# A change to a kernel

A Trainium2 kernel in Tile. Each change is traced through the code before it is run; then its result is given, and at the end why.

## The inputs

From the reference program:

~~~python
D_MODEL = 1024
BATCH = 1
SEQ = 512
DEPTH = 2
N_MIXERS = 2
N_GLA = (DEPTH + 1) // 2
N_MLA = DEPTH // 2
EPS = 1e-6
GLA_HEADS = 4
GLA_DK = D_MODEL // 2 // GLA_HEADS
GLA_DV = D_MODEL // GLA_HEADS
GLA_GATE_RANK = 16
GLA_TAU = 16.0
GLA_CHUNK = 64
MLA_HEADS = 8
MLA_NOPE = 128
MLA_ROPE = 64
MLA_VDIM = 128
MLA_Q_RANK = 384
MLA_KV_RANK = 256
ROPE_THETA = 10000.0
Q_BLOCK = 128
D_FF = -(-8 * D_MODEL // (3 * 256)) * 256
DEPTH_2 = 1
POOL_WIDTH = D_MODEL // 2
POOL_GROUPS = 4
POOL_GROUP_WIDTH = POOL_WIDTH // POOL_GROUPS
POOL_WINDOWS = (2, 4, 8, 16)
CONV_WIDTH = D_MODEL // 2
CONV_KERNEL = 31
N_BRANCHES = 2
IN_WIDTH = POOL_WIDTH + 2 * CONV_WIDTH + N_BRANCHES * D_MODEL
PEER_HEADS = 8
PEER_KEY_DIM = 256
PEER_HALF_DIM = PEER_KEY_DIM // 2
N_KEYS = 128
N_EXPERTS = N_KEYS * N_KEYS
PEER_TOPK_HALF = 16
PEER_TOPK = 16
PEER_CHUNK = 128
N_MOD = 6
_drawn_inputs = setup_inputs
def setup_inputs(seed=0):
    out = dict(first_inputs(seed))
    for name, value in second_inputs(seed + 1).items():
        if name != "x":
            out[name + "_2"] = value
    return out
def setup_inputs(seed=0):
    import zlib
    import numpy as np
    out = dict(_drawn_inputs(seed))
    spreads = {}
    factors = {'norm_mix': 2.87,
     'norm_ffn': 2.754,
     'gla_g_out': 4.477,
     'mla_g_q': 8.0,
     'mla_g_kv': 8.0,
     'final_norm': 2.723,
     'ada_b_2': 5.742,
     'norm1_g_2': 4.989,
     'b_in_2': 34.98,
     'pool_scale_2': 6.468,
     'dw_bias_2': 64.0,
     'conv_ln_g_2': 46.677,
     'conv_ln_b_2': 64.0,
     'norm2_g_2': 19.119}
    for name, (base, spread) in spreads.items():
        noise = np.random.default_rng([zlib.crc32(name.encode()), seed]).standard_normal(out[name].shape)
        drawn = base * np.exp(spread * noise) if base else spread * noise
        out[name] = __import__('jax').numpy.asarray(drawn.astype(out[name].dtype))
    for name, factor in factors.items():
        out[name] = (out[name] * factor).astype(out[name].dtype)
    return out
~~~

## The kernel

This version passes the check below. Parts that the changes do not touch are left out, as marked.

~~~python
from contextlib import ExitStack
from itertools import chain
import numpy as np
import concourse.bass as bass
import concourse.tile as tile
from concourse import mybir
from concourse._compat import with_exitstack
F32 = mybir.dt.float32
F32R = mybir.dt.float32r
I32 = mybir.dt.int32
U32 = mybir.dt.uint32
U8 = mybir.dt.uint8
# ... lines 13 to 16 left out
P = 128
S = 512
D = 1024
KD = 8
NT = 4
# ... lines 22 to 25 left out
HU = UB * P // 2
HS = S // 2
GLA_H = 4
MLA_H = 8
# ... lines 30 to 32 left out
PH = 8
GJ = 8
RAW = 2
AHEAD = 1500
JG = 8
NC1 = 48
NC2 = 52
TS = 16
GTOK = 128
TD = S - GTOK
# ... lines 43 to 51 stand in the diff
ST = (3, 2, 2)
N0 = 3
SPILL = [NA // 2 + (2 * i + 1) * (P // 2 - NA // 2) // (2 * NSP) for i in range(NSP)]
ACT_OB = 2
POOL_LO = ("w_query_2",)
MAGIC = 12582912.0
def _r(a):
    return np.arange(a, a + P)
def _blocks():
    seq = []
    def mat(name, layer, rows, cols):
        for k in range(rows):
            seq.append((name, layer, k, cols))
# ... lines 65 to 69 left out
    for h in range(GLA_H):
        cols += [_r(h * P), _r(512 + h * P)]
    for k in range(KD):
        for c in cols[:M0]:
            seq.append(("gla_w_in", 0, k, c))
    for c in cols[M0:]:
        mat("gla_w_in", 0, KD, c)
    for half in range(2):
        for k in range(KD):
            for c in range(4):
                seq.append(("gla_w_in", 0, k, _r(1024 + half * 512 + c * P)))
        for n in range(4):
            mat("gla_w_in", 0, KD, _r(2048 + (half * 4 + n) * P))
    for n in range(8):
        if n == KD - 2:
            align(2 * KD)
        mat("gla_w_out", 0, KD, _r(n * P))
    def ffn(layer):
        for half in range(2):
            for i in range(half * 11, half * 11 + 11):
                mat("ffn_w_in", layer, KD, _r(i * P))
                mat("ffn_w_in", layer, KD, _r(DFF + i * P))
            for n in range(8):
                if half and n == KD - 2:
                    align(22)
                for k in range(half * 11, half * 11 + 11):
                    seq.append(("ffn_w_out", layer, k, _r(n * P)))
    ffn(0)
    for n in (3, 4, 0, 1, 2):
        mat("mla_w_in", 0, KD, _r(n * P))
# ... lines 100 to 107 stand in the diff
            for c in range(4):
                seq.append(("mla_w_kv_up", 0, k, _r((half * 4 + c) * 256 + P)))
    for j in range(4):
        a = 2 * j * 192 + P + 2 * np.arange(32)
        b = a + 192
# ... lines 113 to 118 stand in the diff
            align(2 * KD)
        mat("mla_w_out", 0, KD, _r(n * P))
    ffn(1)
    for n in range(4, 12):
        mat("w_in_2", 0, KD, _r(n * P))
    for n in range(4):
        mat("w_in_2", 0, KD, _r(n * P))
    for n in range(12, 28):
        mat("w_in_2", 0, KD, _r(n * P))
    for g in range(4):
        seq.append(("pool_w_2", g, 0, _r(0)))
    for n in range(8):
        mat("pool_up_2", 0, 4, _r(n * P))
    for n in range(8):
        mat("conv_out_2", 0, 4, _r(n * P))
    for n in range(8):
        if n == KD - 2:
            align(2 * KD)
        mat("w_out_2", 0, KD, _r(n * P))
    for n in range(16):
        mat("w_query_2", 0, KD, _r(n * P))
# ... lines 140 to 156 left out
C_ID, C_IO, C_CM, C_PR, C_FR, C_SG = 0, 128, 256, 384, 448, 449
NC_ = 450
@with_exitstack
def block_kernel(ctx, tc, x_in, ada0, wst, vec, cst, gmask, smask, pos, ada1, ada2, wgate, keys, ust, uex, vex, out):
    nc = tc.nc
    V, A_, T_, G_, SP = nc.vector, nc.scalar, nc.tensor, nc.gpsimd, nc.sync
    const = ctx.enter_context(tc.tile_pool(name="const", bufs=1))
    keep = ctx.enter_context(tc.tile_pool(name="keep", bufs=1))
    wp = ctx.enter_context(tc.tile_pool(name="wp", bufs=2))
    sm = ctx.enter_context(tc.tile_pool(name="sm", bufs=2))
    ps = ctx.enter_context(tc.tile_pool(name="ps", bufs=1, space=PSUM))
    main = ExitStack()
    mn = main.enter_context(tc.tile_pool(name="mn", bufs=1))
    dr = ctx.enter_context(tc.tile_pool(name="dr", bufs=1, space=DRAM))
    def bank(tag="mm"):
        return ps.tile([P, S], F32, tag=tag, bufs=4, name=tag)
    vt = const.tile([P, VOFF["dw_kernel_2"]], F32, name="vt")
    ct = const.tile([P, NC_], F32, name="ct")
    with tc.high_priority(3 * AHEAD):
        SP.dma_start(vt, vec[:, :VOFF["dw_kernel_2"]])
        SP.dma_start(ct, cst)
    ident = ct[:, C_ID:C_ID + P]
# ... lines 179 to 185 left out
    for i, w in enumerate((256, 384, 512, D)):
# ... lines 187 to 191 left out
    hh = [keep.tile([P, S], F32R, name=f"hh{k}") for k in range(KD)]
    hl = [keep.tile([P, S], F32R, name=f"hl{k}") for k in range(KD)]
    mods = [keep.tile([P, 48], F32, name=f"mod{l}") for l in range(3)]
    sca = keep.tile([P, 48], F32, name="sca")
    state = {"i": 0, "pre": [], "ahead": 0}
    def split(hi, lo, src, eng=None):
        state["split"] = (A_.copy(hi, src), (eng or V).tensor_sub(lo, src, hi.bitcast(F32)))
    def parts(raw, eng=None):
        w = []
        for i in range(2):
            hi = wp.tile([P, HU], F32R, tag="whi", bufs=4, name="whi")
            lo = wp.tile([P, HU], F32R, tag="wlo", bufs=4, name="wlo")
            split(hi, lo, raw[:, i * HU:(i + 1) * HU], eng)
            w.append((hi, lo))
# ... lines 206 to 210 left out
    def blk(name, n=1, eng=None):
        while SEQ[state["i"]][0] == "pad":
            state["i"] += 1
        i = state["i"]
        assert SEQ[i][0] == name, (SEQ[i], name)
        u, o = divmod(i, UB)
        assert o + n <= UB
        if state.get("u") != u:
            with tc.high_priority(state["ahead"]):
                raw = wp.tile([P, UB * P], F32, tag="raw", bufs=RAW, name="raw")
                SP.dma_start(raw, wst[u])
                state["w"] = parts(raw, G_ if name in POOL_LO else eng)
            state["u"] = u
        state["i"] = i + n
        return part(state["w"], o * P, n * P)
# ... lines 226 to 232 stand in the diff
        ws = [[blk(name, eng=G_) for _ in ah] for _ in range(count)]
        pre = [bank() for _ in range(count)]
        for half in range(2):
            cs = halves(half)
            for p, w in zip(pre, ws):
                for k, (wh, wl) in enumerate(w):
                    mm3(p[:, cs], wh, wl, ah[k][:, cs], al[k][:, cs], k == 0, k == len(ah) - 1)
        state["pre"] = pre
    def proj(name, ah, al, tag="mm"):
        if state["pre"]:
            return state["pre"].pop(0)
        p = bank(tag)
        n = len(ah)
        for k in range(n):
            wh, wl = blk(name)
            mm3(p, wh, wl, ah[k], al[k], k == 0, k == n - 1)
        return p
    def silu_c(name, l):
        s = sm.tile([P, KD], F32, name=f"sc{l}", bufs=1)
        A_.activation(s, vc(name, 0, KD), AF.Silu)
        return s
    def ada(l, w, sc, bias, pieces=range(6)):
        for p in pieces:
            acc = mn.tile([P, D], F32, tag="acc", bufs=1, name="acc")
            for k in range(KD):
                raw = mn.tile([P, D], F32, tag="araw", bufs=2, name="araw")
                SP.dma_start(raw, w[k * P:(k + 1) * P, p * D:(p + 1) * D])
                if k == 0:
                    V.tensor_scalar(acc, raw, sc[:, 0:1], None, op0=ALU.mult)
                else:
                    V.scalar_tensor_tensor(acc, raw, sc[:, k:k + 1], acc, op0=ALU.mult, op1=ALU.add)
                yield
            hi = mn.tile([P, D], F32R, tag="araw", bufs=2, name="ahi")
            lo = mn.tile([P, D], F32R, tag="araw", bufs=2, name="alo")
            split(hi, lo, acc, eng=G_)
            yield
            pm = bank("acc")
            for n in range(8):
                for i, a in enumerate((hi, lo)):
                    T_.matmul(pm[:, 2 * n:2 * n + 2], a[:, n * P:(n + 1) * P], ones_r, start=i == 0, stop=i == 1)
            V.tensor_add(mods[l][:, p * 8:(p + 1) * 8], pm[:, 0:16:2], bias[:, p * 8:(p + 1) * 8])
# ... lines 274 to 283 left out
        V.scalar_tensor_tensor(o, sc_, 1.0, g, op0=ALU.add, op1=ALU.mult)
        return o
    def small(name, tag, n, dt=F32):
        return sm.tile([P, NT], dt, tag=f"{name}{tag}", name=name)[:, :n]
# ... lines 288 to 290 left out
        V.tensor_single_scalar(i, v.bitcast(I32), 1, op=ALU.logical_shift_right)
# ... lines 292 to 298 left out
    def colsums(p, col, s, width):
        for c in range(s.shape[-1] // P):
            T_.matmul(p[:, col + c:col + c + 1], s[:, c * P:(c + 1) * P], inv[width], start=True, stop=True)
    def bcast(y):
        n = y.shape[-1]
        p = bank("acc")
        for c in range(n):
            T_.transpose(p[:, c * P:(c + 1) * P], y[:, c:c + 1].to_broadcast([P, P]), ident)
        return p[:, :n * P]
    class Sq:
# ... lines 309 to 311 left out
        def add(self, src, scale=None, half=None):
# ... lines 313 to 315 left out
            kw = {} if scale is None else {"scale": scale}
            state["sq"] = A_.activation(s, src[:, cs], AF.Square, **kw)
# ... lines 318 to 334 left out
        def mean(self, tag, half=None, eps=EPS):
# ... lines 336 to 338 left out
            if self.apart:
                V.reduce_sum(v, p[:, :(self.apart + 1) * NT].rearrange("p (i c) -> p c i", c=NT),
                             axis=mybir.AxisListType.X)
# ... lines 342 to 350 left out
                tt = mn.tile([P, S], F32, tag="tmp", bufs=2, name="tmp")
# ... lines 352 to 373 left out
    def output_norm(name, ah, al, gate, gain, shift, first, count=3):
# ... lines 375 to 384 left out
    with tc.tile_pool(name="st", bufs=1) as st, tc.high_priority(2 * AHEAD):
# ... lines 386 to 390 left out
        last = {}
# ... lines 392 to 420 left out
        def scaled(k):
            xr.append(st.tile([P, S], F32, tag="xr", bufs=3, name="xr"))
            then(V, "tensor_mul", xr[k], x[k], rs0)
        def normed(k):
            m = md[k]
            kw = dict(bias=m[:, 0:1], scale=m[:, 2:3])
# ... lines 427 to 479 left out
    with tc.tile_pool(name="gla", bufs=1) as gp:
        gm = gp.tile([P, 8, P], U8, name="gm")
        gi = mn.tile([P, 8, P], I32, tag="acc", bufs=1, name="gi")
        SP.dma_start(gi, gmask)
        G_.tensor_copy(gm, gi)
        smk = gp.tile([P, S], F32, tag="at", bufs=4, name="smk")
        SP.dma_start(smk, smask)
        wg = gp.tile([16, S], F32, tag="kn", bufs=3, name="wg")
# ... lines 488 to 498 left out
        glr = gp.tile([16, S], F32, tag="kn", bufs=3, name="glr")
# ... lines 500 to 508 left out
                m = gp.tile([P, S], F32, tag="vn", bufs=8, name="mz")
# ... lines 510 to 521 left out
        def intra(b, q, k):
            b4 = b.rearrange("p (c i) -> p c i", c=NT)
            last = b4[:, :, P - 1:P]
            qx = gp.tile([P, S], F32, tag="qi", bufs=3, name="qi")
# ... lines 526 to 533 left out
            a = gp.tile([P, S], F32, tag="at", bufs=4, name="at")
            G_.memset(a, 0.0)
            a4 = a.rearrange("p (c i) -> p c i", c=NT)
            for li, s in enumerate(LEVELS + (0,)):
                if li == KXL:
# ... lines 539 to 541 left out
                    kn = gp.tile([P, S], F32, tag="kn", bufs=3, name="kn")
# ... lines 543 to 570 left out
        def output(h, vn, sr, a, qx, kn, el):
            st = None
            po = [bank("acc"), bank("acc")]
# ... lines 574 to 602 left out
        def values():
            pv = [bank("mm") for _ in range(NT)]
            for k in range(KD):
                wh, wl = blk("gla_w_in", 4)
                for c in range(NT):
                    s = slice(c * P, (c + 1) * P)
                    T_.matmul(pv[c], hh[k][:, s], wh, start=k == 0, stop=False)
                    T_.matmul(pv[c], hl[k][:, s], wh, start=False, stop=False)
                    T_.matmul(pv[c], hh[k][:, s], wl, start=False, stop=k == KD - 1)
            out_ = []
            for c in range(NT):
                v_ = gp.tile([P, S], F32, tag="vn", bufs=8, name="vn")
                A_.copy(v_, pv[c])
                out_.append(v_)
            return out_
        qk, ins, vn, sr, og = {}, {}, {}, {}, []
        bs, n = gates()
        for what in GLA_ORDER.split():
            kind, h = what[0], int(what[1])
            if kind == "q":
                qk[h] = [first.pop(0) if first else qk_tile(i) for i in range(2)]
                step(3)
            elif kind == "i":
                ins[h] = intra(bs[h], *qk[h])
            elif kind == "v":
                vn[h] = values()
            elif kind == "r":
                p = proj("gla_w_in", hh, hl)
# ... lines 631 to 633 left out
            else:
                if h == 2:
                    for i, o in enumerate(og):
                        split(hh[i], hl[i], o)
                    og = []
                og += output(h, vn[h // 2], [sr[2 * h], sr[2 * h + 1]], *ins[h])
        rest()
        for i, o in enumerate(og):
            split(hh[4 + i], hl[4 + i], o)
        output_norm("gla_w_out", hh, hl, mods[0][:, 16:24], gains(0, 1, vc("norm_ffn", 0, KD)),
                    mods[0][:, 24:32], "ffn_w_in")
    def ffn(l, sqs, norm, first):
        gate = mods[l][:, 40:48]
        with tc.tile_pool(name=f"ffn{l}", bufs=1) as fp:
            for half in range(2):
                fh, fl = [], []
                for i in range(11):
                    p = proj("ffn_w_in", hh, hl)
                    s = fp.tile([P, S], F32, tag="s", bufs=2, name="s")
                    A_.activation(s, p, AF.Silu)
                    p = proj("ffn_w_in", hh, hl)
# ... lines 655 to 657 left out
                    split(a, c, s)
                    fh.append(a)
                    fl.append(c)
                    step(3)
                for n in range(KD - 2 * half):
                    residual(n, proj("ffn_w_out", fh, fl), gate)
                    if half:
                        for sq, scale in sqs:
                            sq.pool = sq.pool or fp
                            sq.add(x[n], scale=scale and scale(n))
            rest()
            tail("ffn_w_out", fh, fl, gate, sqs, norm)
            ahead(first, hh, hl)
    side["g"] = chain(ada(0, ada1[0], sc0, vc("ada_b", 0, 48), [5]), ada(1, ada1[1], sc0, vc("ada_b", 48, 48)))
    sq0 = Sq(mn, "a", KD, D)
# ... lines 673 to 676 left out
    def rope(mp):
        posi = mp.tile([P, S], I32, tag="m5", name="posi")
        SP.dma_start(posi, pos.to_broadcast([P, S]))
        ang = mp.tile([P, S], F32, tag="m6", name="ang")
        V.tensor_copy(ang, posi)
        V.tensor_scalar(ang, ang, ct[:, C_FR:C_FR + 1], None, op0=ALU.mult)
        cosT = mp.tile([P, S], F32, name="cosT")
        sinT = mp.tile([P, S], F32, name="sinT")
        tp = 2.0 * np.pi
        parts = []
        r_ = tp
        for _ in range(5):
            m, ex = np.frexp(r_)
            c_ = float(np.ldexp(np.round(m * 2048) / 2048, int(ex))) if r_ else 0.0
            parts.append(c_)
            r_ -= c_
        tq = mp.tile([P, S], F32, tag="m7", name="tq")
# ... lines 694 to 700 stand in the diff
        V.scalar_tensor_tensor(ang, tw, -parts[0], ang, op0=ALU.mult, op1=ALU.add)
        for i in range(1, 5):
            V.scalar_tensor_tensor(ang, tq, -parts[i], ang, op0=ALU.mult, op1=ALU.add)
            V.scalar_tensor_tensor(ang, tw, -parts[i], ang, op0=ALU.mult, op1=ALU.add)
        PI = 3.1415925
        V.tensor_scalar(ang, ang, PI, -PI, op0=ALU.min, op1=ALU.max)
        A_.activation(sinT, ang, AF.Sin)
        V.tensor_scalar(sinT, sinT, ct[:, C_SG:C_SG + 1], None, op0=ALU.mult)
        V.tensor_scalar(tw, ang, float(np.pi / 2), None, op0=ALU.add)
        V.tensor_scalar(tq, tw, float(np.pi), -tp, op0=ALU.is_gt, op1=ALU.mult)
        V.tensor_add(tw, tw, tq)
        V.tensor_scalar(tw, tw, PI, -PI, op0=ALU.min, op1=ALU.max)
        A_.activation(cosT, tw, AF.Sin)
        return cosT, sinT
    with tc.tile_pool(name="mla", bufs=1) as mp:
        cq = {}
        ch, cl = {}, {}
        def latent(ns, width):
            sq = Sq(mn, "a", len(ns), width)
            for n in ns:
                p = proj("mla_w_in", hh, hl)
                c = mp.tile([P, S], F32, tag=f"m{n}", name="cq")
                A_.copy(c, p)
                sq.add(c)
                cq[n] = c
            return sq
        def latent_norm(ns, sq, gname, tag):
# ... lines 728 to 736 stand in the diff
        sqq = latent((0, 1, 2), 384)
        with tc.issue_after(state["norm"].ins), tc.issue_after(last.ins):
            cosT, sinT = rope(mp)
# ... lines 740 to 759 stand in the diff
            for k in range(2):
                wh, wl = blk("mla_w_kv_up", 4)
                for c in range(NT):
                    s = slice(c * P, (c + 1) * P)
                    T_.matmul(pv[c], ckh[k][:, s], wh, start=k == 0, stop=False)
                    T_.matmul(pv[c], ckl[k][:, s], wh, start=False, stop=False)
                    T_.matmul(pv[c], ckh[k][:, s], wl, start=False, stop=k == 1)
            for c in range(NT):
# ... lines 768 to 813 stand in the diff
    sq1, sg1 = Sq(mn, "a", KD, D), Sq(None, "b", KD, D)
    m1s = []
    def norm_both(half):
        m2 = sg1.mean("o", half, 0.0)
        m1 = sq1.mean("n", half)
        V.scalar_tensor_tensor(m2, m1, EPS, m2, op0=ALU.mult, op1=ALU.add)
        r2 = rsqrt(m2, "o")
        g = sca[:, 4 * KD:5 * KD]
        if half == 0:
            gains(2, 0, vc("norm1_g_2", 0, KD))
            V.tensor_mul(g, g, vc("final_norm", 0, KD))
        modulated(bcast(r2), g, mods[2][:, 0:KD], half)
        m1s.append(m1)
# ... lines 827 to 832 left out
    with tc.tile_pool(name="b2", bufs=1) as bp:
        PADC = TAPS - 1
# ... lines 835 to 837 left out
        for n in range(4):
            p = proj("w_in_2", hh, hl)
            t = bp.tile([P, PADC + S], F32, tag=f"glu{n}", name="glu")
            V.memset(t[:, :PADC], 0.0)
            A_.activation(t[:, PADC:], p, AF.Identity, bias=vc("b_in_2", 4 + n))
            glu.append(t)
        yc = []
        for n in range(4):
            p = proj("w_in_2", hh, hl)
            t = mn.tile([P, S], F32, tag="tmp", bufs=2, name="tmp")
            A_.activation(t, p, AF.Sigmoid, bias=vc("b_in_2", 8 + n))
# ... lines 849 to 861 left out
        def conv3():
            for j in range(TAPS):
                a, w = tap(3, j)
                if j == 0:
                    A_.activation(yc[3], a, AF.Identity, scale=w, bias=vc("dw_bias_2", 3))
                else:
                    t = bp.tile([P, S], F32, tag="ct", bufs=4, name="ct")
                    A_.activation(t, a, AF.Copy, scale=w)
                    G_.tensor_add(yc[3], yc[3], t)
# ... lines 871 to 873 left out
        for g in range(4):
            p = proj("w_in_2", hh, hl)
            step(4)
            w = WINDOWS[g]
            pt = bp.tile([P, 16 + S], F32, tag="pp", bufs=2, name="pp")
            G_.memset(pt[:, :16], 0.0)
            A_.activation(pt[:, 16:], p, AF.Identity, bias=vc("b_in_2", g))
            cur, sh = pt, 1
            while sh < w:
                nx = bp.tile([P, 16 + S], F32, tag="pq", bufs=2, name="pq")
                G_.memset(nx[:, :16], 0.0)
                G_.tensor_add(nx[:, 16:], cur[:, 16:], cur[:, 16 - sh:16 + S - sh])
                cur, sh = nx, sh * 2
            mean = bp.tile([P, S], F32, tag="pm", bufs=1, name="pm")
            V.scalar_tensor_tensor(mean, cur[:, 16:], 1.0 / w, pt[:, 16:], op0=ALU.mult, op1=ALU.subtract)
            e = sm.tile([P, 16], F32, tag="e16", name="e16")
            V.tensor_mul(e, cur[:, 16:32], ct[:, C_PR + 16 * g:C_PR + 16 * g + 16])
            V.tensor_sub(mean[:, :16], e, pt[:, 16:32])
            a = bp.tile([P, S], F32R, name=f"ph{g}")
            c = bp.tile([P, S], F32R, name=f"pl{g}")
            split(a, c, mean)
            ph_.append(a)
            pl_.append(c)
        sg, g3 = [], conv3()
        for n in range(16):
            p = proj("w_in_2", hh, hl)
            t = bp.tile([P, S], F32, name=f"sg{n}")
            last = A_.activation(t, p, AF.Sigmoid, bias=vc("b_in_2", 12 + n))
# ... lines 902 to 908 left out
        for g in range(4):
            p = bank("mm")
            wh, wl = blk("pool_w_2")
            mm3(p, wh, wl, ph_[g], pl_[g], True, True)
            t = mn.tile([P, S], F32, tag="tmp", bufs=2, name="tmp")
# ... lines 914 to 927 left out
        for n in range(4):
            V.scalar_tensor_tensor(yc[n], yc[n], vc("conv_ln_g_2", n), rs, op0=ALU.mult, op1=ALU.mult)
            t = mn.tile([P, S], F32, tag="tmp", bufs=2, name="tmp")
            A_.activation(t, yc[n], AF.Sigmoid, bias=vc("conv_ln_b_2", n))
            V.scalar_tensor_tensor(yc[n], yc[n], vc("conv_ln_b_2", n), t, op0=ALU.add, op1=ALU.mult)
            ch_.append(bp.tile([P, PADC + S], F32R, tag=f"glu{n}", name="ch")[:, :S])
            cl_.append(bp.tile([P, 16 + S], F32R, tag=("pp", "pq")[n // 2], bufs=2, name="cl")[:, :S])
# ... lines 935 to 946 left out
    with tc.tile_pool(name="peer", bufs=1) as pp:
# ... lines 948 to 957 left out
                raw = wp.tile([P, 2048], F32, tag="raw", bufs=RAW, name="raw")
                SP.dma_start(raw.rearrange("p (j d) -> p j d", j=4) if rearr else raw, src)
                return parts(raw, eng)
        def up(j2, eng=None, spill=None):
# ... lines 962 to 973 left out
        def back(j2, spill):
            for jj in range(2):
                a = pp.tile([P, TD], F32, tag="a", bufs=NA, name="a")
                SP.dma_start(a, spilled[spill + jj])
                acts[2 * j2 + jj] = a
        with tc.tile_pool(name="sel", bufs=1) as sp:
            cho = {}
            def select(c, h, q1, q2):
                if c not in cho:
                    cho[c] = (sp.tile([P, PH, 2, 16], F32, tag="vv", bufs=3, name="vv"),
                              sp.tile([P, PH, 2, 16], U32, tag="ii", bufs=3, name="ii"),
                              sp.tile([P, PH, 16], F32, tag="top", bufs=3, name="top"),
                              sp.tile([P, PH, 16], U32, tag="po", bufs=3, name="po"))
                vv, ii, top, po = cho[c]
                p = bank("acc")
                for half, q in enumerate((q1, q2)):
                    T_.matmul(p[:, half * P:(half + 1) * P], q, ky[:, half, :], start=True, stop=True)
# ... lines 991 to 1000 left out
                G_.tensor_add(cd[:, :NC1].rearrange("p (a b) -> p a b", b=16),
                             vv[:, h, 0, :3, None].to_broadcast([P, 3, 16]),
                             vv[:, h, 1, None, :].to_broadcast([P, 3, 16]))
                G_.tensor_add(cd[:, NC1:].rearrange("p (a b) -> p a b", b=4),
                             vv[:, h, 0, 3:, None].to_broadcast([P, 13, 4]),
                             vv[:, h, 1, None, :4].to_broadcast([P, 13, 4]))
                tv, ti = top[:, h, :], po[:, h, :]
# ... lines 1008 to 1013 left out
            def choose(c):
                vv, ii, top, po = cho.pop(c)
                g = sp.tile([P, PH, 16], F32, tag="g", bufs=1, name="g")
                V.tensor_sub(g, top, top[:, :, 0:1].to_broadcast([P, PH, 16]))
                A_.activation(g, g, AF.Exp)
                sx = sm.tile([P, PH], F32, tag="sx", name="sx")
                V.reduce_sum(sx, g, axis=mybir.AxisListType.X)
                V.reciprocal(sx, sx)
                V.tensor_mul(g, g, sx[:, :, None].to_broadcast([P, PH, 16]))
                If = sp.tile([P, PH, 2, 16], F32, tag="if", bufs=1, name="if_")
                G_.tensor_copy(If, ii)
                fl = []
                for op, by in ((ALU.logical_shift_right, 4), (ALU.logical_shift_right, 2),
                               (ALU.bitwise_and, 12), (ALU.bitwise_and, 3)):
                    du = sp.tile([P, PH, 16], U32, tag="du", bufs=2, name="du")
                    V.tensor_single_scalar(du, po, by, op=op)
                    df = sp.tile([P, PH, 16], F32, tag=f"df{len(fl)}", bufs=1, name="df")
                    A_.copy(df, du)
                    fl.append(df)
# ... lines 1033 to 1040 left out
                res = [g]
                for half, df in enumerate((s4, b12)):
                    e = sp.tile([P, PH, 16], F32, tag=f"ix{half}", bufs=1, name="e")
                    for h0 in range(0, PH, 2):
                        hs = slice(h0, h0 + 2)
                        eq = sp.tile([P, 2, 16, 16], F32, tag="eq", bufs=2, name="eq")
                        V.tensor_tensor(out=eq, in0=df[:, hs, :, None].to_broadcast([P, 2, 16, 16]),
                                        in1=iota[:, None, None, 0:16].to_broadcast([P, 2, 16, 16]),
                                        op=ALU.is_equal)
                        G_.tensor_mul(eq, eq, If[:, hs, half, None, :].to_broadcast([P, 2, 16, 16]))
                        V.reduce_sum(e[:, hs], eq, axis=mybir.AxisListType.X)
                    res.append(e)
                return [r.rearrange("p h k -> p (h k)") for r in res]
            todo = list(enumerate(SPILL))
            def fill(n):
                for _ in range(min(n, len(todo))):
                    i, j2 = todo.pop(0)
# ... lines 1058 to 1068 stand in the diff
                A_.mul(nit, p[:, 2 * P:3 * P], -1.0)
                io4 = iota[:, None, :].to_broadcast([P, 4, P])
                rows = IT[1][:, c0:c0 + P]
                dg = sp.tile([P, 2, P], F32, tag="dg", bufs=1, name="dg")
                V.tensor_scalar(dg[:, 0], rows, -7.5, 1.0 / 16, op0=ALU.add, op1=ALU.mult)
                V.tensor_scalar(dg[:, 0], dg[:, 0], MAGIC, None, op0=ALU.add)
                V.tensor_scalar(dg[:, 0], dg[:, 0], MAGIC, None, op0=ALU.subtract)
                V.scalar_tensor_tensor(dg[:, 1], dg[:, 0], -16.0, rows, op0=ALU.mult, op1=ALU.add)
                for s in range(c0 // TS, (c0 + P) // TS):
                    if s % 4 == 0:
                        hs = slice(s * TS - c0, s * TS - c0 + 64)
# ... lines 1080 to 1087 left out
                    for t4 in range(TS // 4):
# ... lines 1089 to 1091 left out
                        ts = slice(t0 % 64, t0 % 64 + 4)
                        (G_ if t4 else V).tensor_mul(
# ... lines 1094 to 1099 left out
                        else:
                            for t in range(4):
                                A_.activation(ob[:, t], iota, AF.Abs, bias=nit[:, t0 - c0 + t:t0 - c0 + t + 1])
                            A_.activation(ob, ob, AF.Relu, bias=1.0, scale=-1.0)
                        p = bank("acc")
                        for t in range(4):
                            T_.matmul(p[:, t * P:(t + 1) * P], ob[:, t, :], oa[:, t, :], start=True, stop=True)
                        A_.copy(st[:, :, t4 * 4:t4 * 4 + 4].rearrange("p j t -> p t j"),
# ... lines 1108 to 1111 left out
            for h in range(PH):
                qq, ql = [], []
                for half in range(2):
                    p = proj("w_query_2", hh, hl)
                    t = sp.tile([P, 3 * P], F32, tag="q", bufs=4, name="q")
                    A_.copy(t, p[:, P:])
                    l = sp.tile([P, P], F32, name=f"ql{h}_{half}")
                    A_.copy(l, p[:, 0:P])
                    qq.append(t)
                    ql.append(l)
                for c in range(1, NT):
                    cs = slice((c - 1) * P, c * P)
                    select(c, h, qq[0][:, cs], qq[1][:, cs])
                late.append(ql)
            for c in range(1, NT):
                matrices(c)
            for h in range(PH):
                select(0, h, late[h][0], late[h][1])
            if GTOK:
                res = choose(0)
                V.tensor_copy(gates, res[0])
                V.scalar_tensor_tensor(eidx, res[1], 128.0, res[2], op0=ALU.mult, op1=ALU.add)
            else:
                matrices(0)
# ... lines 1136 to 1145 stand in the diff
                        t = ep.tile([P, P], F32, tag="hs", bufs=2, name="hs")
                        V.tensor_add(t, hh[k][:, :P].bitcast(F32), hl[k][:, :P].bitcast(F32))
                        T_.transpose(p[:, (k % 4) * P:(k % 4 + 1) * P], t, ident)
                        if k % 4 == 3:
                            A_.copy(hn[:, (k - 3) * P:(k + 1) * P], p)
                y = ep.tile([P, D], F32, name="y")
                act = ep.tile([P, P], F32, name="act")
                for i in range(2 * P):
                    n = i % P
                    r = ep.tile([P, D], F32, tag="rows", bufs=NROW, name="rows")
                    G_.indirect_dma_start(out=r, out_offset=None, in_=uex if i < P else vex,
                                          in_offset=bass.IndirectOffsetOnAxis(ap=eidx[:, n:n + 1], axis=0))
                    if i < P:
                        V.scalar_tensor_tensor(r, r, 1.0, hn, op0=ALU.mult, op1=ALU.mult,
                                               accum_out=act[:, n:n + 1])
# ... lines 1161 to 1168 left out
                for k in range(KD):
                    if k % 4 == 0:
                        p = bank("mm")
                    T_.transpose(p[:, (k % 4) * P:(k % 4 + 1) * P], y[:, k * P:(k + 1) * P], ident)
# ... lines 1173 to 1191 left out
            for g in range(P // GJ):
                Wh, Wl = [], []
                for j in range(g * GJ, (g + 1) * GJ):
# ... lines 1195 to 1200 left out
                    wl = ep.tile([P, TD], F32R, tag="wl_", bufs=GJ, name="wl_")
                    split(wh, wl, acts[j])
                    Wh.append(wh)
                    Wl.append(wl)
                for half in range(2):
                    acc = [bank("acc") for _ in range(4)]
                    for j4 in range(GJ // 4):
# ... lines 1208 to 1210 left out
                        for j in range(4):
                            for dd in range(4):
                                o = j * 512 + dd * P
                                i = j4 * 4 + j
                                mm3(acc[dd][:, :TD], *part(v, o, P), Wh[i], Wl[i],
                                    i == 0, i == GJ - 1)
                    for dd in range(4):
                        n = half * 4 + dd
                        last = V.scalar_tensor_tensor(x[n][:, GTOK:], acc[dd][:, :TD], mods[2][:, 40 + n:41 + n],
                                                      x[n][:, GTOK:], op0=ALU.mult, op1=ALU.add)
                    ups(GJ // 4)
                    with tc.issue_after(last.ins):
# ... lines 1223 to 1254 left out
def _constants():
# ... lines 1256 to 1265 left out
    for n, s in enumerate(LEVELS):
        lo, up = (i // s) % 2 == 0, (i // s) % 2 == 1
        gm[:, n] = lo[:, None] & up[None, :] & ((i // (2 * s))[:, None] == (i // (2 * s))[None, :])
    gm[:, 7] = np.eye(P)
    sm = np.ones((P, S), np.float32)
    sm[:, ::P] = 0.0
    return c, gm, sm
def kernel(**inputs):
# ... lines 1274 to 1298 left out
    args = [nc.dram_tensor(k, v.shape, mybir.dt.from_np(v.dtype), kind="ExternalInput").ap()
            for k, v in arrays.items()]
    args.append(nc.dram_tensor("out_0_dram", (D, S), F32, kind="ExternalOutput").ap())
# ... lines 1302 to 1306 left out
~~~

## The check

Each version is built for the chip and then run in the instruction-level simulator with its race detector on. The run must end, and the outputs must be finite and agree with the reference within bounds. A version can fail by a data race, a semaphore race, a deadlock, NaN or inf, wrong values, a read of memory that it has not written, or a refusal by the build. The simulator fills memory that was never written with NaN and refuses most reads of bytes that still belong to an earlier tile. Tile gives a tile its slot at its first write; tiles of one tag take their slots in the order in which the code first writes them, while other ready work may be reordered; a deadlock over slots is found when the kernel is built. The race detector takes semaphore waits and drains, with what follows from them, as order. Queue order serves between TensorE's matmuls and transposes, except in the row-tile case below; on another engine it does not order a compute instruction's write after an earlier compute instruction's read, whatever the distance. It also counts as data races, when nothing orders them, two engines on one PSUM bank and 32-partition quadrant, reads included; two matmuls from different row tiles of one tiling mode into one bank and quadrant; and two Pool instructions in which different Q7 cores both read or both write the same 16 partitions, the cores being counted from each operand's start partition. A wait on an engine's compute instruction covers its earlier compute instructions. Most reads of SBUF or PSUM bytes last written under another tensor's name are refused, padding included.

## Change 1, to the kernel above

~~~diff
--- before.py
+++ after.py
@@ -43,9 +43,10 @@
 NA = 16
 NROW = 7
 NSP = 12
-FILL = 2
+FILL = (3, 2, 2)
 FIRST = 16
 M0 = 6
+HNU = 4
 GLA_ORDER = "q0 q1 i0 q2 i1 q3 i2 v0 r0 r1 i3 r2 r3 o0 o1 v1 r4 r5 r6 r7 o2 o3"
 RECT = 32
 KXL = 1
@@ -100,8 +101,6 @@
     e = 640 + 2 * np.arange(32)
     mat("mla_w_in", 0, KD, np.concatenate([e, e + 1, e, e + 1]))
     mat("mla_w_in", 0, KD, np.concatenate([e + 1, e, e + 1, e]))
-    for h in range(MLA_H):
-        mat("mla_w_kv_up", 0, 2, _r(h * 256))
     seq.extend([("pad",)] * ((-len(seq)) % 4))
     for half in range(2):
         for k in range(2):
@@ -113,6 +112,7 @@
         mat("mla_w_q_up", 0, 3, np.concatenate([a, a + 1, b, b + 1]))
         mat("mla_w_q_up", 0, 3, np.concatenate([a + 1, a, b + 1, b]))
         for h in (2 * j, 2 * j + 1):
+            mat("mla_w_kv_up", 0, 2, _r(h * 256))
             mat("mla_w_q_up", 0, 3, _r(h * 192))
     for n in range(8):
         if n == KD - 2:
@@ -226,7 +226,7 @@
     def mm3(out_, wh, wl, ah, al, first, last):
         T_.matmul(out_, wh, ah, start=first, stop=False)
         T_.matmul(out_, wh, al, start=False, stop=False)
-        T_.matmul(out_, wl, ah, start=False, stop=last)
+        state["mm"] = T_.matmul(out_, wl, ah, start=False, stop=last)
     def halves(half):
         return slice(0, S) if half is None else slice(half * HS, (half + 1) * HS)
     def ahead(name, ah, al, count=3):
@@ -694,7 +694,7 @@
         V.tensor_scalar(tq, ang, 1.0 / (tp * 2048), MAGIC, op0=ALU.mult, op1=ALU.add)
         V.tensor_scalar(tq, tq, MAGIC, 2048.0, op0=ALU.subtract, op1=ALU.mult)
         V.scalar_tensor_tensor(ang, tq, -parts[0], ang, op0=ALU.mult, op1=ALU.add)
-        tw = mp.tile([P, S], F32, tag="pr", bufs=4, name="tw")
+        tw = mp.tile([P, S], F32, tag="qn0", bufs=2, name="tw")
         V.scalar_tensor_tensor(sinT, tq, -parts[1], ang, op0=ALU.mult, op1=ALU.add)
         V.tensor_scalar(tw, sinT, 1.0 / tp, MAGIC, op0=ALU.mult, op1=ALU.add)
         V.tensor_scalar(tw, tw, MAGIC, None, op0=ALU.subtract)
@@ -728,9 +728,8 @@
             rs = bcast(sq.rsqrt(tag))
             for i, n in enumerate(ns):
                 V.scalar_tensor_tensor(cq[n], cq[n], vc(gname, i), rs, op0=ALU.mult, op1=ALU.mult)
-                kw = {"tag": "pT", "bufs": 4} if n > 2 else {}
-                ch[n] = mp.tile([P, S], F32R, name=f"ch{n}", **kw)
-                cl[n] = mp.tile([P, S], F32R, name=f"cl{n}", **kw)
+                ch[n] = mp.tile([P, S], F32R, name=f"ch{n}")
+                cl[n] = mp.tile([P, S], F32R, name=f"cl{n}")
                 split(ch[n], cl[n], cq[n])
         skv = latent((3, 4), 256)
         last = state["sq"]
@@ -740,20 +739,16 @@
         latent_norm((3, 4), skv, "mla_g_kv", "o")
         ckh, ckl = [ch[3], ch[4]], [cl[3], cl[4]]
         pa = proj("mla_w_in", hh, hl)
-        kr = mp.tile([P, S], F32, name="kr")
+        kr = mp.tile([P, S], F32, tag="qr", bufs=1, name="kr")
         V.tensor_mul(kr, pa, cosT)
         pb = proj("mla_w_in", hh, hl)
         t = mn.tile([P, S], F32, tag="tmp", bufs=2, name="tmp")
         V.tensor_mul(t, pb, sinT)
         V.tensor_add(kr, kr, t)
+        krh, krl = [mp.tile([P, S], F32R, name=f"kr{i}") for i in range(2)]
+        split(krh, krl, kr)
         latent_norm((0, 1, 2), sqq, "mla_g_q", "n")
         cqh, cql = [ch[n] for n in range(3)], [cl[n] for n in range(3)]
-        kn = []
-        for h in range(MLA_H):
-            p = proj("mla_w_kv_up", ckh, ckl)
-            t = mp.tile([P, S], F32, tag=f"m{h}", name="kn")
-            A_.copy(t, p)
-            kn.append(t)
         vn = [mp.tile([P, 1024], F32, name=f"mv{c}") for c in range(NT)]
         for half in range(2):
             pv = [bank("acc") for _ in range(NT)]
@@ -768,46 +763,72 @@
                 A_.copy(vn[c][:, half * 512:(half + 1) * 512], pv[c])
         scale = 192.0 ** -0.5
         cm = ct[:, C_CM:C_CM + P]
-        for j in range(4):
-            pa = proj("mla_w_q_up", cqh, cql)
-            qr = mp.tile([P, S], F32, tag="qr", bufs=2, name="qr")
-            V.tensor_mul(qr, pa, cosT)
-            pb = proj("mla_w_q_up", cqh, cql)
-            t = mn.tile([P, S], F32, tag="tmp", bufs=2, name="tmp")
-            V.tensor_mul(t, pb, sinT)
-            V.tensor_add(qr, qr, t)
-            for hj in range(2):
-                h = 2 * j + hj
-                p = proj("mla_w_q_up", cqh, cql)
-                qn = mp.tile([P, S], F32, tag="qn", bufs=2, name="qn")
-                A_.copy(qn, p)
-                rr = slice(hj * 64, hj * 64 + 64)
-                po = bank("acc")
-                for qb in range(NT):
-                    n = (qb + 1) * P
-                    qs = slice(qb * P, (qb + 1) * P)
-                    sc = bank("mm")
-                    T_.matmul(sc[:, :n], qn[:, qs], kn[h][:, :n], start=True, stop=False)
-                    T_.matmul(sc[:, :n], qr[rr, qs], kr[rr, :n], start=False, stop=True)
-                    V.tensor_add(sc[:, qs], sc[:, qs], cm)
-                    mx = sm.tile([P, 4], F32, tag="mx", bufs=4, name="mx")
-                    V.reduce_max(mx[:, 0:1], sc[:, :n], axis=mybir.AxisListType.X)
-                    V.tensor_scalar(mx[:, 1:2], mx[:, 0:1], -scale, None, op0=ALU.mult)
-                    pr = mp.tile([P, S], F32, tag="pr", bufs=4, name="pr")
-                    A_.activation(pr[:, :n], sc[:, :n], AF.Exp, bias=mx[:, 1:2], scale=scale,
-                                  accum_out=mx[:, 2:3])
-                    V.reciprocal(mx[:, 3:4], mx[:, 2:3])
-                    V.tensor_scalar(pr[:, :n], pr[:, :n], mx[:, 3:4], None, op0=ALU.mult)
-                    pt = bank("acc")
-                    for kb in range(qb + 1):
-                        T_.transpose(pt[:, kb * P:(kb + 1) * P], pr[:, kb * P:(kb + 1) * P], ident)
-                    pT = mp.tile([P, S], F32, tag="pT", bufs=4, name="pT")
-                    V.tensor_copy(pT[:, :n], pt[:, :n])
-                    for kb in range(qb + 1):
-                        T_.matmul(po[:, qs], vn[kb][:, h * P:(h + 1) * P], pT[:, kb * P:(kb + 1) * P],
-                                  start=kb == 0, stop=kb == qb)
-                A_.copy(hh[h], po)
-                V.tensor_sub(hl[h], po, hh[h].bitcast(F32))
+        qrot, kq = {}, {}
+        def queries(h):
+            if h % 2 == 0:
+                pa = proj("mla_w_q_up", cqh, cql)
+                qr = mp.tile([P, S], F32, tag="qr", bufs=1, name="qr")
+                V.tensor_mul(qr, pa, cosT)
+                pb = proj("mla_w_q_up", cqh, cql)
+                t = mn.tile([P, S], F32, tag="tmp", bufs=2, name="tmp")
+                V.tensor_mul(t, pb, sinT)
+                V.tensor_add(qr, qr, t)
+                for i in range(2):
+                    t = mp.tile([P, S], F32R, tag=f"m{4 + (h + i) % 4}", name="qs")
+                    hi, lo = slice(i * 64, i * 64 + 64), slice(64 - i * 64, 128 - i * 64)
+                    A_.copy(t[hi], qr[hi])
+                    G_.tensor_sub(t[lo], qr[hi], t[hi].bitcast(F32))
+                    qrot[h + i] = t
+            kn = [mp.tile([P, S], F32R, tag=f"m{2 * i + h % 2}", name="kn") for i in range(2)]
+            split(*kn, proj("mla_w_kv_up", ckh, ckl))
+            qn = [mp.tile([P, S], F32R, tag=f"qn{i}", bufs=2, name="qn") for i in range(2)]
+            split(*qn, proj("mla_w_q_up", cqh, cql))
+            kq[h] = kn, qn
+        def weigh(h):
+            kn, qn = kq.pop(h)
+            qx = qrot.pop(h)
+            rr = slice(h % 2 * 64, h % 2 * 64 + 64)
+            prs = []
+            for qb in range(NT):
+                n = (qb + 1) * P
+                qs = slice(qb * P, (qb + 1) * P)
+                sc = bank("mm")
+                T_.matmul(sc[:, :n], qn[0][:, qs], kn[0][:, :n], start=True, stop=False)
+                T_.matmul(sc[:, :n], qx[:, qs], krh[:, :n], start=False, stop=False)
+                T_.matmul(sc[:, :n], qx[rr, qs], krl[rr, :n], start=False, stop=False)
+                T_.matmul(sc[:, :n], qn[1][:, qs], kn[0][:, :n], start=False, stop=False)
+                T_.matmul(sc[:, :n], qn[0][:, qs], kn[1][:, :n], start=False, stop=True)
+                V.tensor_add(sc[:, qs], sc[:, qs], cm)
+                mx = sm.tile([P, 4], F32, tag="mx", bufs=4, name="mx")
+                V.reduce_max(mx[:, 0:1], sc[:, :n], axis=mybir.AxisListType.X)
+                V.tensor_scalar(mx[:, 1:2], mx[:, 0:1], -scale, None, op0=ALU.mult)
+                pr = mp.tile([P, n], F32, tag=f"pr{qb}", bufs=1, name="pr")
+                A_.activation(pr, sc[:, :n], AF.Exp, bias=mx[:, 1:2], scale=scale, accum_out=mx[:, 2:3])
+                V.reciprocal(mx[:, 3:4], mx[:, 2:3])
+                V.tensor_scalar(pr, pr, mx[:, 3:4], None, op0=ALU.mult)
+                prs.append(pr)
+            return prs
+        def attend(h, prs):
+            po = bank("acc")
+            for qb, pr in enumerate(prs):
+                n = (qb + 1) * P
+                qs = slice(qb * P, (qb + 1) * P)
+                pt = bank("acc")
+                for kb in range(qb + 1):
+                    T_.transpose(pt[:, kb * P:(kb + 1) * P], pr[:, kb * P:(kb + 1) * P], ident)
+                pT = mp.tile([P, n], F32, tag=f"pT{qb}", bufs=1, name="pT")
+                V.tensor_copy(pT, pt[:, :n])
+                for kb in range(qb + 1):
+                    T_.matmul(po[:, qs], vn[kb][:, h * P:(h + 1) * P], pT[:, kb * P:(kb + 1) * P],
+                              start=kb == 0, stop=kb == qb)
+            A_.copy(hh[h], po)
+            V.tensor_sub(hl[h], po, hh[h].bitcast(F32))
+        queries(0)
+        for h in range(MLA_H):
+            prs = weigh(h)
+            if h + 1 < MLA_H:
+                queries(h + 1)
+            attend(h, prs)
         output_norm("mla_w_out", hh, hl, mods[1][:, 16:24], gains(1, 1, vc("norm_ffn", KD, KD)),
                     mods[1][:, 24:32], "ffn_w_in")
     side["g"] = ada(2, ada2, silu_c("c_2", 1), vc("ada_b_2", 0, 48))
@@ -1058,11 +1079,12 @@
                     up(j2, spill=2 * i)
             def matrices(c):
                 res = choose(c)
-                fill(FILL)
+                fill(FILL[c - 1])
                 c0 = c * P - GTOK
                 p = bank("acc")
-                for i in range(3):
-                    T_.transpose(p[:, i * P:(i + 1) * P], res[i], ident)
+                with tc.issue_after(state["mm"].ins):
+                    for i in range(3):
+                        T_.transpose(p[:, i * P:(i + 1) * P], res[i], ident)
                 for i in range(3):
                     A_.copy(IT[i][:, c0:c0 + P], p[:, i * P:(i + 1) * P])
                 nit = sp.tile([P, P], F32, tag="nit", bufs=1, name="nit")
@@ -1136,10 +1158,12 @@
             fill(NSP)
             for j2 in range(NA // 2):
                 up(j2, eng=V)
+                if j2 == HNU:
+                    mark = state["mm"]
         with tc.tile_pool(name="exp", bufs=1) as ep:
             def gathered():
                 hn = ep.tile([P, D], F32, name="hn")
-                with tc.high_priority(2 * AHEAD):
+                with tc.high_priority(2 * AHEAD), tc.issue_after(mark.ins):
                     for k in range(KD):
                         if k % 4 == 0:
                             p = bank("acc")
~~~

### Trace

1. Hunks in order.
- Constants: FILL becomes a tuple, HNU = 4 is new.
- SEQ: the eight kn matrices of `mla_w_kv_up` move from before the pad to just before each head's `mla_w_q_up`.
- `mm3` keeps its last matmul in `state["mm"]`.
- `rope`: `tw` moves from tag `pr` to `qn0`, bufs=2.
- `latent_norm`: `ch3`, `ch4`, `cl3`, `cl4` get slots of their own.
- `kr` moves to tag `qr`, bufs=1; new tiles `kr0`, `kr1`; the kn loop goes.
- Attention becomes `queries`, `weigh`, `attend`; tags m0 to m7, qn0, qn1, pr0 to pr3, pT0 to pT3, banks `mm` and `acc`.
- `matrices`: `FILL[c - 1]`, and transposes under `issue_after`.
- `mark`, and an `issue_after` in `gathered`.

2. Does the weight stream still match the reads? In `_blocks`, group j gives two rotary matrices of 3 blocks, then for each of two heads 2 kv_up blocks and 3 q_up blocks. `queries(h)` at h=0 reads q_up, q_up, kv_up, q_up; h=1 reads kv_up, q_up; h=6 again starts with the rotary pair; h=7 is the last. `ckh` has 2 tiles and `cqh` has 3, matching the counts. The value reads `blk("mla_w_kv_up", 4)` come right after the pad to a multiple of 4. `raw` is 2048 wide, so UB = 16, and aligned fours never cross a unit. Calls run `queries(h + 1)` in rising h, so the assertion in `blk` holds. The later `align` recounts from len(seq), as far as its use shows. Closed.

3. Is the score the same sum? `kr` has 128 rows from the columns `[e, e + 1, e, e + 1]`, two copies of 64. For even h, t[0:64] is the rounded query and t[64:128] is `qr[0:64] - t[0:64]`. `qx` against `krh` over 128 rows gives (hi + lo)·krh. `qx[rr]` against `krl[rr]` adds hi·krl, since rr = 0:64 holds hi. For odd h, hi = 64:128, lo = 0:64, rr = 64:128: consistent. The nope part is q0k0 + q1k0 + q0k1. Only lo·lo products are dropped, as `mm3` drops them everywhere. Values hold.

4. Are the operands legal? `A_.copy(t[hi], qr[hi])` covers 64 partitions at 0 or 64, all SBUF. `G_.tensor_sub(t[lo], qr[hi], t[hi].bitcast(F32))` has both inputs at one start and its output at the other 64-partition start; nothing lies in PSUM. The existing `split(..., eng=G_)` already has Pool write F32R. The K=64 matmul takes both operands at the same start, 0 or 64, and the Trainium skill on TensorE puts row tiles at 32-aligned starts tied to the operands' start partition. It names no bar on float32r there. No refusal is visible.

5. Do the shifted Pool operands make a Q7 race? For i=0 the output at 64 is written by cores 0 to 3; for i=1 the output at 0 is too. The two go to different tiles. Which Pool accesses touch the same bytes through another core? Tag m4 is written at h=0 with i=0 and again at h=4 with i=0: same starts. m5 always has i=1. kn in m0 to m3 is split on V, and the m5 to m7 tiles of `rope` are V's, a DMA's and ACT's. The reads of `qr` are 0:64 and 64:128, disjoint. Pool reads t[hi] and writes t[lo], disjoint. For memory of an earlier pool, ACT's write of t[hi] comes first and waits for the slot's release; the Pool write then waits for ACT through t[hi]. Later reuse follows the matmuls that read `qx`, which waited on Pool. On shared bytes there is no race; whether Pool writes of other tiles reach the same 16 partitions through other cores is left open.

6. Is every byte of qs written before `qx[:, qs]` is read? hi by ACT and lo by Pool make 128 partitions, 512 columns, under the one tile. `krh`, `krl` are written whole by `split`. `pr` is [P, n] and the Exp writes all of it; `pT` is [P, n] and one V copy writes all; for qb=2, n=384, and the transposes fill the same 384 columns of `pt`. Closed.

7. Slots and deadlock. First writes on m0: cq[0], kn(0), kn(2)... ; m2: cq[2], lo of kn(0), lo of kn(2). cq's last reads are in `latent_norm`, earlier. kn(1) takes m1 and m3 while `weigh(0)` reads m0 and m2; kn(2) comes after `weigh(1)` in the code, so `weigh(0)` is past. Rotary: h=0 takes m4, m5; `queries(2)`, after `weigh(1)`, takes m6, m7; `queries(4)` takes m4, m5 after `weigh(3)`; h=6 takes m6, m7 after `weigh(5)`. `qr` has one slot: kr, then four qr, each fully read by ACT and Pool earlier in the code than the next write. `tw` leaves qn0 before the first qn. pr0 to pr3 are held from `weigh(h)` through `attend(h)`, and `weigh(h + 1)` follows. No writer waits on a later reader.

8. Banks. `weigh` takes four `mm` tiles, each freed after its Exp; `queries` takes `mm` one or two at a time. `attend` takes `po` and four `pt` on four `acc` banks: `pt` of qb=3 needs the bank of `pt` qb=0, which V's copy frees. `po`'s first write follows `pt` of qb=0 and waits for none of the later ones. No cycle.

9. Row tiles. In one `sc` group a 128-row matmul, another, then a 64-row one, then two 128-row ones. Are there two row tiles of one mode in one bank? Within a head rr is fixed, so only one 64-row tile occurs. Heads h and h+1 use the other tile, but a reused `sc` bank is first read by V and ACT, and its new writer waits for those. The full-array matmuls are another tiling mode. The removed code mixed a 128-row and a 64-row matmul in the same bank, and the change adds only full ones before and after the 64-row one, in program order; the Trainium skill states that matmuls start and complete in order. Only the group's first matmul has start=True. Closed.

10. Space. Old `mla`: kr 2, m 16, qr 4, qn 4, pr 8, pT 8 (with ch3/4 inside), ch/cl 12, mv 16, cos/sin 4: 74 KiB. New: qr 2, m 16, kr0/kr1 4, qn0/qn1 8, pr 5, pT 5, ch/cl 20, mv 16, cos/sin 4: 80 KiB, up 6. The limit cannot be formed from the printed lines, but `b2`, opened beside the same long-lived pools, shows sg 32, ph/pl 16, ct 8, glu over 8, pp and pq over 8, pm 2: above 74 KiB with tiles left out, likely `yc`. An overflow is not shown.

11. `FILL[c - 1]`: c runs 1, 2, 3, so indices 0 to 2; 3+2+2 = 7 of 12, and `fill(NSP)` takes the rest. `state["mm"]` exists since the first `mm3`, and is an instruction earlier in the code than the transposes. Their bank `p` is requested after the banks of `up`. An edge backwards in code order cannot close a cycle here as long as no writer waits for a slot on a later access of the tile that holds it.

12. `mark` is set at j2 == 4 of range(8), so it is bound before `gathered` runs. The body of `up` is left out, but `state["mm"]` is an earlier matmul either way. The edge touches only TensorE instructions; `hn`'s first writes on `acc` already follow the `up` banks in the code. It delays, and removes no wait.

13. Forecast: no fault is found. The riskiest new access is the shifted Pool write `G_.tensor_sub(t[lo], ...)`; the tag `m{4 + (h + i) % 4}` keeps the same start for every `qs` tile of a slot. Remaining doubt lies in the 6 KiB growth and the 64-row float32r matmul. The version should pass.

Verdict before the run: it passes the check (chance of passing: 77 in 100).

### Result

The version passed the check.

## Why change 1 passed

A near version deadlocked:

~~~text
DeadlockException: Deadlock detected!
Tile araw_7703 (needed by I-7704, InstDMACopy from kernel.py::259) is waiting for a slot of tag 'araw' (without tag= or offset=, a tile's tag is its name) of pool 'mn' (bufs=2); all of that tag's slots are held by ahi_7613, alo_7614.
Tile pT_5867 (needed by I-5868, InstTensorCopy from kernel.py::813) is waiting for a slot of tag 'pT' (without tag= or offset=, a tile's tag is its name) of pool 'mla' (bufs=4); all of that tag's slots are held by ch3_5591, ch4_5596, cl3_5592, cl4_5597.
[cut]
~~~

From that version to this one (the hunks that bear on the fault; 2 others are left out):

~~~diff
--- before.py
+++ after.py
@@ -729,7 +729,6 @@
             for i, n in enumerate(ns):
                 V.scalar_tensor_tensor(cq[n], cq[n], vc(gname, i), rs, op0=ALU.mult, op1=ALU.mult)
-                kw = {"tag": "pT", "bufs": 4} if n > 2 else {}
-                ch[n] = mp.tile([P, S], F32R, name=f"ch{n}", **kw)
-                cl[n] = mp.tile([P, S], F32R, name=f"cl{n}", **kw)
+                ch[n] = mp.tile([P, S], F32R, name=f"ch{n}")
+                cl[n] = mp.tile([P, S], F32R, name=f"cl{n}")
                 split(ch[n], cl[n], cq[n])
         skv = latent((3, 4), 256)
@@ -765,56 +764,70 @@
         scale = 192.0 ** -0.5
         cm = ct[:, C_CM:C_CM + P]
-        for j in range(4):
-            pa = proj("mla_w_q_up", cqh, cql)
-            qr = mp.tile([P, S], F32, tag="qr", bufs=2, name="qr")
-            V.tensor_mul(qr, pa, cosT)
-            pb = proj("mla_w_q_up", cqh, cql)
-            t = mn.tile([P, S], F32, tag="tmp", bufs=2, name="tmp")
-            V.tensor_mul(t, pb, sinT)
-            V.tensor_add(qr, qr, t)
-            qs_ = []
-            for hj in range(2):
-                t = mp.tile([P, S], F32R, tag=f"m{4 + (2 * j + hj) % 4}", name="qs")
-                hi, lo = slice(hj * 64, hj * 64 + 64), slice(64 - hj * 64, 128 - hj * 64)
-                A_.copy(t[hi], qr[hi])
-                G_.tensor_sub(t[lo], qr[hi], t[hi].bitcast(F32))
-                qs_.append(t)
-            for hj in range(2):
-                h = 2 * j + hj
-                kn = [mp.tile([P, S], F32R, tag=f"m{2 * i + h % 2}", name="kn") for i in range(2)]
-                split(*kn, proj("mla_w_kv_up", ckh, ckl))
-                qn = [mp.tile([P, S], F32R, tag=f"qn{i}", bufs=2, name="qn") for i in range(2)]
-                split(*qn, proj("mla_w_q_up", cqh, cql))
-                rr = slice(hj * 64, hj * 64 + 64)
-                qx = qs_[hj]
-                po = bank("acc")
-                for qb in range(NT):
-                    n = (qb + 1) * P
-                    qs = slice(qb * P, (qb + 1) * P)
-                    sc = bank("mm")
-                    T_.matmul(sc[:, :n], qn[0][:, qs], kn[0][:, :n], start=True, stop=False)
-                    T_.matmul(sc[:, :n], qx[:, qs], krh[:, :n], start=False, stop=False)
-                    T_.matmul(sc[:, :n], qx[rr, qs], krl[rr, :n], start=False, stop=False)
-                    T_.matmul(sc[:, :n], qn[1][:, qs], kn[0][:, :n], start=False, stop=False)
-                    T_.matmul(sc[:, :n], qn[0][:, qs], kn[1][:, :n], start=False, stop=True)
-                    V.tensor_add(sc[:, qs], sc[:, qs], cm)
-                    mx = sm.tile([P, 4], F32, tag="mx", bufs=4, name="mx")
-                    V.reduce_max(mx[:, 0:1], sc[:, :n], axis=mybir.AxisListType.X)
-                    V.tensor_scalar(mx[:, 1:2], mx[:, 0:1], -scale, None, op0=ALU.mult)
-                    pr = mp.tile([P, S], F32, tag="pr", bufs=4, name="pr")
-                    A_.activation(pr[:, :n], sc[:, :n], AF.Exp, bias=mx[:, 1:2], scale=scale,
-                                  accum_out=mx[:, 2:3])
-                    V.reciprocal(mx[:, 3:4], mx[:, 2:3])
-                    V.tensor_scalar(pr[:, :n], pr[:, :n], mx[:, 3:4], None, op0=ALU.mult)
-                    pt = bank("acc")
-                    for kb in range(qb + 1):
-                        T_.transpose(pt[:, kb * P:(kb + 1) * P], pr[:, kb * P:(kb + 1) * P], ident)
-                    pT = mp.tile([P, S], F32, tag="pT", bufs=4, name="pT")
-                    V.tensor_copy(pT[:, :n], pt[:, :n])
-                    for kb in range(qb + 1):
-                        T_.matmul(po[:, qs], vn[kb][:, h * P:(h + 1) * P], pT[:, kb * P:(kb + 1) * P],
-                                  start=kb == 0, stop=kb == qb)
-                A_.copy(hh[h], po)
-                V.tensor_sub(hl[h], po, hh[h].bitcast(F32))
+        qrot, kq = {}, {}
+        def queries(h):
+            if h % 2 == 0:
+                pa = proj("mla_w_q_up", cqh, cql)
+                qr = mp.tile([P, S], F32, tag="qr", bufs=1, name="qr")
+                V.tensor_mul(qr, pa, cosT)
+                pb = proj("mla_w_q_up", cqh, cql)
+                t = mn.tile([P, S], F32, tag="tmp", bufs=2, name="tmp")
+                V.tensor_mul(t, pb, sinT)
+                V.tensor_add(qr, qr, t)
+                for i in range(2):
+                    t = mp.tile([P, S], F32R, tag=f"m{4 + (h + i) % 4}", name="qs")
+                    hi, lo = slice(i * 64, i * 64 + 64), slice(64 - i * 64, 128 - i * 64)
+                    A_.copy(t[hi], qr[hi])
+                    G_.tensor_sub(t[lo], qr[hi], t[hi].bitcast(F32))
+                    qrot[h + i] = t
+            kn = [mp.tile([P, S], F32R, tag=f"m{2 * i + h % 2}", name="kn") for i in range(2)]
+            split(*kn, proj("mla_w_kv_up", ckh, ckl))
+            qn = [mp.tile([P, S], F32R, tag=f"qn{i}", bufs=2, name="qn") for i in range(2)]
+            split(*qn, proj("mla_w_q_up", cqh, cql))
+            kq[h] = kn, qn
+        def weigh(h):
+            kn, qn = kq.pop(h)
+            qx = qrot.pop(h)
+            rr = slice(h % 2 * 64, h % 2 * 64 + 64)
+            prs = []
+            for qb in range(NT):
+                n = (qb + 1) * P
+                qs = slice(qb * P, (qb + 1) * P)
+                sc = bank("mm")
+                T_.matmul(sc[:, :n], qn[0][:, qs], kn[0][:, :n], start=True, stop=False)
+                T_.matmul(sc[:, :n], qx[:, qs], krh[:, :n], start=False, stop=False)
+                T_.matmul(sc[:, :n], qx[rr, qs], krl[rr, :n], start=False, stop=False)
+                T_.matmul(sc[:, :n], qn[1][:, qs], kn[0][:, :n], start=False, stop=False)
+                T_.matmul(sc[:, :n], qn[0][:, qs], kn[1][:, :n], start=False, stop=True)
+                V.tensor_add(sc[:, qs], sc[:, qs], cm)
+                mx = sm.tile([P, 4], F32, tag="mx", bufs=4, name="mx")
+                V.reduce_max(mx[:, 0:1], sc[:, :n], axis=mybir.AxisListType.X)
+                V.tensor_scalar(mx[:, 1:2], mx[:, 0:1], -scale, None, op0=ALU.mult)
+                pr = mp.tile([P, n], F32, tag=f"pr{qb}", bufs=1, name="pr")
+                A_.activation(pr, sc[:, :n], AF.Exp, bias=mx[:, 1:2], scale=scale, accum_out=mx[:, 2:3])
+                V.reciprocal(mx[:, 3:4], mx[:, 2:3])
+                V.tensor_scalar(pr, pr, mx[:, 3:4], None, op0=ALU.mult)
+                prs.append(pr)
+            return prs
+        def attend(h, prs):
+            po = bank("acc")
+            for qb, pr in enumerate(prs):
+                n = (qb + 1) * P
+                qs = slice(qb * P, (qb + 1) * P)
+                pt = bank("acc")
+                for kb in range(qb + 1):
+                    T_.transpose(pt[:, kb * P:(kb + 1) * P], pr[:, kb * P:(kb + 1) * P], ident)
+                pT = mp.tile([P, n], F32, tag=f"pT{qb}", bufs=1, name="pT")
+                V.tensor_copy(pT, pt[:, :n])
+                for kb in range(qb + 1):
+                    T_.matmul(po[:, qs], vn[kb][:, h * P:(h + 1) * P], pT[:, kb * P:(kb + 1) * P],
+                              start=kb == 0, stop=kb == qb)
+            A_.copy(hh[h], po)
+            V.tensor_sub(hl[h], po, hh[h].bitcast(F32))
+        queries(0)
+        for h in range(MLA_H):
+            prs = weigh(h)
+            if h + 1 < MLA_H:
+                queries(h + 1)
+            attend(h, prs)
         output_norm("mla_w_out", hh, hl, mods[1][:, 16:24], gains(1, 1, vc("norm_ffn", KD, KD)),
                     mods[1][:, 24:32], "ffn_w_in")
~~~

The change could most easily have broken on slots. Moving `mat("mla_w_kv_up", 0, 2, _r(h * 256))` into the head loop makes `ch3`, `ch4`, `cl3`, `cl4` live until the last head's `proj("mla_w_kv_up", ckh, ckl)`. In the kernel before the change all reads of those four tiles stood in `latent_norm`, the kn loop and the value loop, ahead of the first `pT`, so the four slots of tag `pT` came free in time.

The near version kept `kw = {"tag": "pT", "bufs": 4}` beside the per-head reads. Its message says that `pT_5867` waits while `ch3_5591, ch4_5596, cl3_5592, cl4_5597` hold all four slots. Head 0's first `pT` would need a slot that opens only after later heads' kn projections, and those likely wait in turn for `mm` and `pr` slots held up behind that `pT`.

In this version `ch[n] = mp.tile([P, S], F32R, name=f"ch{n}")` and its `cl` twin give each tile its own tag, and `pT{qb}` is a separate one-slot tag whose tenants are read inside `attend`. The deciding rule, that a tile waits until its tag has a free slot, is in the message. The `araw_7703` wait is likely a consequence. The message is cut, so that link is not shown.

On a chip. No chip run of this version is shown, and a pass in the simulator leaves that open.

The trace in hindsight. Step 7 decided it, but it lists the m, `qr`, qn0 and pr tags and never names the four tiles taken off `pT`, the one place the near version broke; step 1 only records them. Step 10's 74 and 80 KiB recount correctly, though its comparison rests on left-out lines. Step 8 says "`pt` of qb=3 needs the bank of `pt` qb=0". With `po` and `pt` 0 to 2 on four `acc` banks, counting from `po`, `pt` of qb=3 is the fifth tile and takes whichever of those frees, which can only be a `pt`; that part stands, so the count holds. Step 7 slips in a detail, since `split(krh, krl, kr)` reads `kr` on ACT and V, not Pool. The pass settles the space doubt of step 10 and, for the simulator, the 64-row matmul and shifted Pool write.

To carry over. When a change moves the reads of a tile into a later loop, check whether that tile shares a tag with tiles first written in that loop, and whether all its reads still precede the write that needs its slot.
